# Key projections of the three later mixers: weight-stationary products over the joined high and low input, with the partial sums added outside PSUM

A Trainium2 kernel in raw Bass, reviewed for correctness before it was run.

## The reference

~~~python
import math
import jax, jax.numpy as jnp
from jax import lax
import numpy as np
D_MODEL = 1024
BATCH = 1
SEQ = 256
DEPTH = 2
D_FF = 2816
N_NORMS = 6
EPS = 1e-6
HEAD_DIM = 64
CONV_CH = 512
CONV_K = 31
SWA_HQ = 8
SWA_HKV = 2
SWA_G = SWA_HQ // SWA_HKV
WINDOW = 128
BLK = 128
FOX_H = 16
AB_IN = 2 * CONV_CH + SWA_HQ * HEAD_DIM + 2 * SWA_HKV * HEAD_DIM
AB_OUT = CONV_CH + SWA_HQ * HEAD_DIM
FOX_IN = 3 * FOX_H * HEAD_DIM + FOX_H
FOX_OUT = FOX_H * HEAD_DIM
NEG = -1e30
def _rmsnorm(x, g):
    xf = x.astype(jnp.float32)
    y = xf * lax.rsqrt(jnp.mean(xf * xf, axis=-1, keepdims=True) + EPS)
    return (y * g.astype(jnp.float32)).astype(x.dtype)
def _swiglu(x, wg, wu, wd):
    return (jax.nn.silu(x @ wg) * (x @ wu)) @ wd
def _alibi_slopes(n):
    return jnp.asarray([2.0 ** (-8.0 * (i + 1) / n) for i in range(n)], dtype=jnp.float32)
def _conv_module(u, gate, w, b, ln_g, ln_b):
    a = u * jax.nn.sigmoid(gate)
    y = lax.conv_general_dilated(
        a, w.reshape(CONV_K, 1, CONV_CH).astype(a.dtype),
        window_strides=(1,), padding=[(CONV_K - 1, 0)],
        dimension_numbers=("NWC", "WIO", "NWC"),
        feature_group_count=CONV_CH) + b
    yf = y.astype(jnp.float32)
    mu = jnp.mean(yf, axis=-1, keepdims=True)
    var = jnp.mean(jnp.square(yf - mu), axis=-1, keepdims=True)
    yf = (yf - mu) * lax.rsqrt(var + EPS) * ln_g.astype(jnp.float32) + ln_b.astype(jnp.float32)
    return jax.nn.silu(yf).astype(u.dtype)
def _swa_sinks(q, k, v, sinks):
    b, s, _, dh = q.shape
    nb = s // BLK
    qb = q.reshape(b, nb, BLK, SWA_HKV, SWA_G, dh)
    kb = k.reshape(b, nb, BLK, SWA_HKV, dh)
    vb = v.reshape(b, nb, BLK, SWA_HKV, dh)
    pad = ((0, 0), (1, 0), (0, 0), (0, 0), (0, 0))
    kk = jnp.concatenate([jnp.pad(kb, pad)[:, :-1], kb], axis=2)
    vv = jnp.concatenate([jnp.pad(vb, pad)[:, :-1], vb], axis=2)
    sc = jnp.einsum("bnqhgd,bnkhd->bnhgqk", qb, kk).astype(jnp.float32) / math.sqrt(dh)
    t_loc = jnp.arange(BLK)[:, None]
    s_loc = jnp.arange(2 * BLK)[None, :]
    dist = t_loc + BLK - s_loc
    valid = (dist >= 0) & (dist < WINDOW)
    mask = valid[None] & ((jnp.arange(nb)[:, None, None] > 0) | (s_loc >= BLK)[None])
    slopes = _alibi_slopes(SWA_HQ).reshape(SWA_HKV, SWA_G)
    sc = sc - slopes[:, :, None, None] * dist.astype(jnp.float32)
    sc = jnp.where(mask[None, :, None, None], sc, NEG)
    sink = jnp.broadcast_to(sinks.astype(jnp.float32).reshape(SWA_HKV, SWA_G)[None, None, :, :, None, None],
                            sc.shape[:-1] + (1,))
    p = jax.nn.softmax(jnp.concatenate([sc, sink], axis=-1), axis=-1)[..., :-1]
    o = jnp.einsum("bnhgqk,bnkhd->bnqhgd", p.astype(v.dtype), vv)
    return o.reshape(b, s, SWA_HQ * dh)
def _fox_attention(q, k, v, zf, b_f):
    b, s, h, dh = q.shape
    nb = s // BLK
    qh = q.transpose(0, 2, 1, 3)
    kh = k.transpose(0, 2, 1, 3)
    vh = v.transpose(0, 2, 1, 3)
    logf = jax.nn.log_sigmoid(zf.astype(jnp.float32) + b_f.astype(jnp.float32))
    c = jnp.cumsum(logf.transpose(0, 2, 1), axis=-1)
    key_pos = jnp.arange(s)
    def one_block(i):
        start = i * BLK
        qs = lax.dynamic_slice_in_dim(qh, start, BLK, axis=2)
        cs = lax.dynamic_slice_in_dim(c, start, BLK, axis=2)
        sc = jnp.einsum("bhqd,bhkd->bhqk", qs, kh).astype(jnp.float32) / math.sqrt(dh)
        sc = sc + cs[..., :, None] - c[..., None, :]
        tpos = start + jnp.arange(BLK)
        sc = jnp.where(tpos[:, None] >= key_pos[None, :], sc, NEG)
        p = jax.nn.softmax(sc, axis=-1)
        return jnp.einsum("bhqk,bhkd->bhqd", p.astype(vh.dtype), vh)
    o = lax.map(one_block, jnp.arange(nb))
    return o.transpose(1, 0, 3, 2, 4).reshape(b, s, h * dh)
def _mixer_even(h, w_in, conv_w, conv_b, ln_g, ln_b, sinks, w_out):
    b, s, _ = h.shape
    z = h @ w_in
    o0 = CONV_CH
    o1 = o0 + CONV_CH
    o2 = o1 + SWA_HQ * HEAD_DIM
    o3 = o2 + SWA_HKV * HEAD_DIM
    u, gate = z[..., :o0], z[..., o0:o1]
    q = z[..., o1:o2].reshape(b, s, SWA_HQ, HEAD_DIM)
    k = z[..., o2:o3].reshape(b, s, SWA_HKV, HEAD_DIM)
    v = z[..., o3:].reshape(b, s, SWA_HKV, HEAD_DIM)
    a_out = _conv_module(u, gate, conv_w, conv_b, ln_g, ln_b)
    b_out = _swa_sinks(q, k, v, sinks)
    return jnp.concatenate([a_out, b_out], axis=-1) @ w_out
def _mixer_odd(h, w_in, b_f, w_out):
    b, s, _ = h.shape
    z = h @ w_in
    hd = FOX_H * HEAD_DIM
    q = z[..., :hd].reshape(b, s, FOX_H, HEAD_DIM)
    k = z[..., hd:2 * hd].reshape(b, s, FOX_H, HEAD_DIM)
    v = z[..., 2 * hd:3 * hd].reshape(b, s, FOX_H, HEAD_DIM)
    zf = z[..., 3 * hd:]
    return _fox_attention(q, k, v, zf, b_f) @ w_out
def first_inputs(seed: int = 0) -> dict:
    key = jax.random.key(seed)
    ks = jax.random.split(key, 16)
    n_even = (DEPTH + 1) // 2
    n_odd = DEPTH // 2
    f32 = jnp.float32
    nrm = lambda k, shp, fan: jax.random.normal(k, shp, f32) * fan ** -0.5
    return {
        "x": jax.random.normal(ks[0], (BATCH, SEQ, D_MODEL), f32),
        "norm_g": 1.0 + 0.05 * jax.random.normal(ks[1], (DEPTH, N_NORMS, D_MODEL), f32),
        "ffn_w_gate": nrm(ks[2], (DEPTH, 2, D_MODEL, D_FF), D_MODEL),
        "ffn_w_up": nrm(ks[3], (DEPTH, 2, D_MODEL, D_FF), D_MODEL),
        "ffn_w_down": nrm(ks[4], (DEPTH, 2, D_FF, D_MODEL), D_FF),
        "ab_w_in": nrm(ks[5], (n_even, D_MODEL, AB_IN), D_MODEL),
        "conv_w": nrm(ks[6], (n_even, CONV_K, CONV_CH), CONV_K),
        "conv_b": 0.02 * jax.random.normal(ks[7], (n_even, CONV_CH), f32),
        "conv_ln_g": 1.0 + 0.05 * jax.random.normal(ks[8], (n_even, CONV_CH), f32),
        "conv_ln_b": 0.02 * jax.random.normal(ks[9], (n_even, CONV_CH), f32),
        "swa_sinks": 0.5 * jax.random.normal(ks[10], (n_even, SWA_HQ), f32),
        "ab_w_out": nrm(ks[11], (n_even, AB_OUT, D_MODEL), AB_OUT),
        "fox_w_in": nrm(ks[12], (n_odd, D_MODEL, FOX_IN), D_MODEL),
        "fox_b_f": jax.random.uniform(ks[13], (n_odd, FOX_H), f32, 1.0, 6.0),
        "fox_w_out": nrm(ks[14], (n_odd, FOX_OUT, D_MODEL), FOX_OUT),
    }
def first_block(x, norm_g, ffn_w_gate, ffn_w_up, ffn_w_down, ab_w_in, conv_w, conv_b,
              conv_ln_g, conv_ln_b, swa_sinks, ab_w_out, fox_w_in, fox_b_f, fox_w_out):
    for l in range(DEPTH):
        g = norm_g[l]
        h = _swiglu(_rmsnorm(x, g[0]), ffn_w_gate[l, 0], ffn_w_up[l, 0], ffn_w_down[l, 0])
        x = x + 0.5 * _rmsnorm(h, g[1])
        h = _rmsnorm(x, g[2])
        if l % 2 == 0:
            i = l // 2
            h = _mixer_even(h, ab_w_in[i], conv_w[i], conv_b[i], conv_ln_g[i], conv_ln_b[i],
                            swa_sinks[i], ab_w_out[i])
        else:
            i = l // 2
            h = _mixer_odd(h, fox_w_in[i], fox_b_f[i], fox_w_out[i])
        x = x + _rmsnorm(h, g[3])
        h = _swiglu(_rmsnorm(x, g[4]), ffn_w_gate[l, 1], ffn_w_up[l, 1], ffn_w_down[l, 1])
        x = x + 0.5 * _rmsnorm(h, g[5])
    return x
CHUNK = 64
N_A_LAYERS = DEPTH // 2
N_B_LAYERS = DEPTH - N_A_LAYERS
A_HEADS = 8
A_DQK = D_MODEL // 16
A_DV = D_MODEL // 8
A_QK = A_HEADS * A_DQK
A_V = A_HEADS * A_DV
A_IN = 2 * A_QK + 2 * A_V + 2 * A_HEADS
B_HEADS = 16
B_DH = D_MODEL // B_HEADS
B_DIM = B_HEADS * B_DH
LEFT_CHUNKS = 8
BAND = (LEFT_CHUNKS + 1) * CHUNK
MAX_REL = 256
N_REL = 2 * MAX_REL + 1
D_FF_2 = -(-8 * D_MODEL // (3 * 256)) * 256
NEG_INIT = -1e30
def rmsnorm(x, g):
    x32 = x.astype(jnp.float32)
    y = x32 * lax.rsqrt(jnp.mean(x32 * x32, axis=-1, keepdims=True) + EPS) * g.astype(jnp.float32)
    return y.astype(x.dtype)
def swiglu(h, w_gate, w_up, w_down):
    return (jax.nn.silu(h @ w_gate) * (h @ w_up)) @ w_down
def mlstm_mixer(h, w_in, b_gate, g_head, w_out):
    B, S, _ = h.shape
    nc = S // CHUNK
    proj = h @ w_in
    q = proj[..., :A_QK].astype(jnp.float32).reshape(B, S, A_HEADS, A_DQK)
    k = proj[..., A_QK:2 * A_QK].astype(jnp.float32).reshape(B, S, A_HEADS, A_DQK) * (A_DQK ** -0.5)
    v = proj[..., 2 * A_QK:2 * A_QK + A_V].astype(jnp.float32).reshape(B, S, A_HEADS, A_DV)
    o_pre = proj[..., 2 * A_QK + A_V:2 * A_QK + 2 * A_V]
    gates = proj[..., 2 * A_QK + 2 * A_V:].astype(jnp.float32) + b_gate.astype(jnp.float32)
    i_log = gates[..., :A_HEADS]
    f_log = jax.nn.log_sigmoid(gates[..., A_HEADS:])
    def to_chunks(t):
        return t.reshape(B, nc, CHUNK, A_HEADS, -1).transpose(1, 0, 3, 2, 4)
    def gate_chunks(t):
        return t.reshape(B, nc, CHUNK, A_HEADS).transpose(1, 0, 3, 2)
    tri = jnp.tril(jnp.ones((CHUNK, CHUNK), dtype=bool))
    def step(carry, xs):
        C, n, m = carry
        qc, kc, vc, ic, fc = xs
        b = jnp.cumsum(fc, axis=-1)
        logD = b[..., :, None] - b[..., None, :] + ic[..., None, :]
        logD = jnp.where(tri, logD, -jnp.inf)
        inter = b + m[..., None]
        m_j = jnp.maximum(inter, jnp.max(logD, axis=-1))
        D = jnp.exp(logD - m_j[..., None])
        w_inter = jnp.exp(inter - m_j)
        s = jnp.einsum('bhld,bhsd->bhls', qc, kc) * D
        num = jnp.einsum('bhls,bhsv->bhlv', s, vc) + w_inter[..., None] * jnp.einsum('bhvd,bhld->bhlv', C, qc)
        den = jnp.sum(s, axis=-1) + w_inter * jnp.einsum('bhd,bhld->bhl', n, qc)
        h_out = num / jnp.maximum(jnp.abs(den), jnp.exp(-m_j))[..., None]
        bL = b[..., -1]
        a = bL[..., None] - b + ic
        m_new = jnp.maximum(bL + m, jnp.max(a, axis=-1))
        wa = jnp.exp(a - m_new[..., None])
        decay = jnp.exp(bL + m - m_new)
        C_new = decay[..., None, None] * C + jnp.einsum('bhs,bhsv,bhsd->bhvd', wa, vc, kc)
        n_new = decay[..., None] * n + jnp.einsum('bhs,bhsd->bhd', wa, kc)
        return (C_new, n_new, m_new), h_out
    init = (jnp.zeros((B, A_HEADS, A_DV, A_DQK), jnp.float32),
            jnp.zeros((B, A_HEADS, A_DQK), jnp.float32),
            jnp.full((B, A_HEADS), NEG_INIT, jnp.float32))
    _, hs = lax.scan(step, init, (to_chunks(q), to_chunks(k), to_chunks(v),
                                  gate_chunks(i_log), gate_chunks(f_log)))
    hs = hs.transpose(1, 0, 3, 2, 4).reshape(B, S, A_HEADS, A_DV)
    hs = hs * lax.rsqrt(jnp.mean(hs * hs, axis=-1, keepdims=True) + EPS)
    hs = hs.reshape(B, S, A_V) * g_head.astype(jnp.float32)
    hs = jax.nn.sigmoid(o_pre.astype(jnp.float32)) * hs
    return hs.astype(h.dtype) @ w_out
def chunked_relpos_attention(h, w_q, rel_table, w_o, k_sh, v_sh):
    B, S, _ = h.shape
    nc = S // CHUNK
    q = (h @ w_q).reshape(B, S, B_HEADS, B_DH) * (B_DH ** -0.5)
    q_chunks = q.reshape(B, nc, CHUNK, B_HEADS, B_DH).transpose(1, 0, 2, 3, 4)
    pad = ((0, 0), (LEFT_CHUNKS * CHUNK, 0), (0, 0), (0, 0))
    k_pad = jnp.pad(k_sh, pad)
    v_pad = jnp.pad(v_sh, pad)
    qi = jnp.arange(CHUNK)[:, None]
    kj = jnp.arange(BAND)[None, :]
    dist = LEFT_CHUNKS * CHUNK + qi - kj
    rel_idx = jnp.clip(dist, -MAX_REL, MAX_REL) + MAX_REL
    bias = rel_table.astype(jnp.float32)[:, rel_idx]
    def one_chunk(args):
        c, qc = args
        start = c * CHUNK
        kb = lax.dynamic_slice_in_dim(k_pad, start, BAND, axis=1)
        vb = lax.dynamic_slice_in_dim(v_pad, start, BAND, axis=1)
        s = jnp.einsum('bqhd,bkhd->bhqk', qc, kb).astype(jnp.float32) + bias
        valid = (start - LEFT_CHUNKS * CHUNK + jnp.arange(BAND)) >= 0
        s = jnp.where(valid, s, -jnp.inf)
        p = jax.nn.softmax(s, axis=-1)
        return jnp.einsum('bhqk,bkhd->bqhd', p.astype(vb.dtype), vb)
    out = lax.map(one_chunk, (jnp.arange(nc), q_chunks))
    out = out.transpose(1, 0, 2, 3, 4).reshape(B, S, B_DIM)
    return out @ w_o
def second_inputs(seed: int = 0) -> dict:
    key = jax.random.key(seed)
    ks = jax.random.split(key, 20)
    nrm = jax.random.normal
    f32 = jnp.float32
    x = nrm(ks[0], (BATCH, SEQ, D_MODEL), f32)
    a_w_in = nrm(ks[1], (N_A_LAYERS, D_MODEL, A_IN), f32) * D_MODEL ** -0.5
    a_b_gate = jnp.concatenate([0.1 * nrm(ks[2], (N_A_LAYERS, A_HEADS), f32),
                                3.0 + 0.5 * nrm(ks[3], (N_A_LAYERS, A_HEADS), f32)], axis=-1)
    a_g_head = 1.0 + 0.05 * nrm(ks[4], (N_A_LAYERS, A_V), f32)
    a_w_out = nrm(ks[5], (N_A_LAYERS, A_V, D_MODEL), f32) * A_V ** -0.5
    b_w_q = nrm(ks[6], (N_B_LAYERS, D_MODEL, B_DIM), f32) * D_MODEL ** -0.5
    b_rel_bias = 0.1 * nrm(ks[7], (N_B_LAYERS, B_HEADS, N_REL), f32)
    b_w_o = nrm(ks[8], (N_B_LAYERS, B_DIM, D_MODEL), f32) * B_DIM ** -0.5
    kv_norm_g = 1.0 + 0.05 * nrm(ks[9], (D_MODEL,), f32)
    w_kv = nrm(ks[10], (D_MODEL, 2 * B_DIM), f32) * D_MODEL ** -0.5
    norm_mix_g = 1.0 + 0.05 * nrm(ks[11], (DEPTH, D_MODEL), f32)
    norm_ffn_g = 1.0 + 0.05 * nrm(ks[12], (DEPTH, D_MODEL), f32)
    ffn_w_gate = nrm(ks[13], (DEPTH, D_MODEL, D_FF_2), f32) * D_MODEL ** -0.5
    ffn_w_up = nrm(ks[14], (DEPTH, D_MODEL, D_FF_2), f32) * D_MODEL ** -0.5
    ffn_w_down = nrm(ks[15], (DEPTH, D_FF_2, D_MODEL), f32) * D_FF_2 ** -0.5
    final_norm_g = 1.0 + 0.05 * nrm(ks[16], (D_MODEL,), f32)
    return {"x": x, "a_w_in": a_w_in, "a_b_gate": a_b_gate, "a_g_head": a_g_head,
            "a_w_out": a_w_out, "b_w_q": b_w_q, "b_rel_bias": b_rel_bias, "b_w_o": b_w_o,
            "kv_norm_g": kv_norm_g, "w_kv": w_kv, "norm_mix_g": norm_mix_g,
            "norm_ffn_g": norm_ffn_g, "ffn_w_gate": ffn_w_gate, "ffn_w_up": ffn_w_up,
            "ffn_w_down": ffn_w_down, "final_norm_g": final_norm_g}
def second_block(x, a_w_in, a_b_gate, a_g_head, a_w_out, b_w_q, b_rel_bias, b_w_o,
              kv_norm_g, w_kv, norm_mix_g, norm_ffn_g, ffn_w_gate, ffn_w_up,
              ffn_w_down, final_norm_g):
    B, S, _ = x.shape
    h = x
    k_sh = None
    v_sh = None
    for l in range(DEPTH):
        if l == N_A_LAYERS:
            kv = rmsnorm(h, kv_norm_g) @ w_kv
            k_sh = kv[..., :B_DIM].reshape(B, S, B_HEADS, B_DH)
            v_sh = kv[..., B_DIM:].reshape(B, S, B_HEADS, B_DH)
        hn = rmsnorm(h, norm_mix_g[l])
        if l < N_A_LAYERS:
            h = h + mlstm_mixer(hn, a_w_in[l], a_b_gate[l], a_g_head[l], a_w_out[l])
        else:
            j = l - N_A_LAYERS
            h = h + chunked_relpos_attention(hn, b_w_q[j], b_rel_bias[j], b_w_o[j], k_sh, v_sh)
        h = h + swiglu(rmsnorm(h, norm_ffn_g[l]), ffn_w_gate[l], ffn_w_up[l], ffn_w_down[l])
    return rmsnorm(h, final_norm_g)
def setup_inputs(seed=0):
    out = dict(first_inputs(seed))
    for name, value in second_inputs(seed + 1).items():
        if name != "x":
            out[name + "_2"] = value
    return out
def reference(
    x, norm_g, ffn_w_gate, ffn_w_up, ffn_w_down, ab_w_in, conv_w, conv_b, conv_ln_g, conv_ln_b,
    swa_sinks, ab_w_out, fox_w_in, fox_b_f, fox_w_out, a_w_in_2, a_b_gate_2, a_g_head_2,
    a_w_out_2, b_w_q_2, b_rel_bias_2, b_w_o_2, kv_norm_g_2, w_kv_2, norm_mix_g_2, norm_ffn_g_2,
    ffn_w_gate_2, ffn_w_up_2, ffn_w_down_2, final_norm_g_2,
):
    x = first_block(
        x, norm_g, ffn_w_gate, ffn_w_up, ffn_w_down, ab_w_in, conv_w, conv_b, conv_ln_g,
        conv_ln_b, swa_sinks, ab_w_out, fox_w_in, fox_b_f, fox_w_out,
    )
    return second_block(
        x, a_w_in_2, a_b_gate_2, a_g_head_2, a_w_out_2, b_w_q_2, b_rel_bias_2, b_w_o_2,
        kv_norm_g_2, w_kv_2, norm_mix_g_2, norm_ffn_g_2, ffn_w_gate_2, ffn_w_up_2, ffn_w_down_2,
        final_norm_g_2,
    )
_drawn_inputs = setup_inputs
def setup_inputs(seed=0):
    import zlib
    import numpy as np
    out = dict(_drawn_inputs(seed))
    spreads = {}
    factors = {'a_g_head_2': 4.106, 'b_rel_bias_2': 8.0, 'kv_norm_g_2': 5.711}
    for name, (base, spread) in spreads.items():
        noise = np.random.default_rng([zlib.crc32(name.encode()), seed]).standard_normal(out[name].shape)
        drawn = base * np.exp(spread * noise) if base else spread * noise
        out[name] = __import__('jax').numpy.asarray(drawn.astype(out[name].dtype))
    for name, factor in factors.items():
        out[name] = (out[name] * factor).astype(out[name].dtype)
    return out
~~~

## The kernel before

This version passed the check below.

Parts that the change does not touch are left out, as marked.

~~~python
import itertools
from contextlib import ExitStack
import concourse.bass as bass
from concourse import mybir
F32 = mybir.dt.float32
F32R = mybir.dt.float32r
BF16 = mybir.dt.bfloat16
ALU = mybir.AluOpType
ACT = mybir.ActivationFunctionType
AX_X = mybir.AxisListType.X
P = 128
S = 256
T = S // P
D = 1024
KB = D // P
FF = 2816
FC = 256
NC = FF // FC
PIECE = 2048
RING = 3
CH = 512
CB = CH // P
TAPS = 31
EPS = 1e-6
NEG = -1e30
DH = 64
N_REL = 513
TABLES = "natural_log_exp_and_others"
SILU_TABLES = "silu_and_others"
SIGMOID_TABLES = "sigmoid_and_others"
SWA, FOX, MLSTM, REL = range(4)
HEADS = {SWA: 8, FOX: 16, MLSTM: 8, REL: 16}
PAIRS = {m: n // 2 for m, n in HEADS.items()}
PAIR0 = {SWA: 0, FOX: 4, MLSTM: 12, REL: 16}
AUG0 = {FOX: 0, MLSTM: 8}
AHEAD = {SWA: 2, FOX: 2, REL: 2}
RMASS0 = {FOX: 0, REL: PAIRS[FOX]}
EARLY = {FOX: "q1", REL: "q1"}
DECAYS = {"k0": (0,), "q0": (1, 2, 3)}
DECAY_BANK = (2, 4, 6, 4)
QK_BANK = (0, 2, 2, 6)
HS_BANK = 4
SEGMENTS = ((0, 0, 0), (P, 1, 0), (2 * P, 1, 1))
O_PAIR0 = {SWA: 0, FOX: 4, REL: 12}
O_BLOCK = {SWA: 4, FOX: 0, REL: 0}
GATES = {FOX: 0, MLSTM: 3}
LF_STEPS = 4
MAX_REL_1 = 256
N_CONST = 30
N_ONES = 5
PHASES = 4
TURNS = 8
PE_CB = 3
# ... lines 54 to 148 left out
def program(nc, A, out):
# ... lines 150 to 154 left out
    with ExitStack() as ctx:
        def sb(name, shape, dt=F32):
            return ctx.enter_context(nc.sbuf_tensor(name, shape, dt))
        def sem(name):
            return ctx.enter_context(nc.semaphore(name))
# ... lines 160 to 249 left out
        ps = ctx.enter_context(nc.psum_tensor("ps", [P, 8, 512], F32))
        y_bank = lambda t: ps[:, 2 * t:2 * t + 2, :]
        g_row = vt[0:1, 0, :]
        G_BANK = 0
        GU_BANKS = {0: (4, 6), 1: (5, 7)}
        GU_LAST, GU_LOOP = (4, 5), 4
        HT_BANK, R_BANK = 3, 2
# ... lines 257 to 285 left out
        gu_copied = sem("gu_copied")
        gu_summed = sem("gu_summed")
        gate_scaled = sem("gate_scaled")
        up_scaled = sem("up_scaled")
        silu_made = sem("silu_made")
        hid_made = sem("hid_made")
        border_hi_half = sem("border_hi_half")
        gu_first_half = sem("gu_first_half")
        gate_first_half = sem("gate_first_half")
        up_first_half = sem("up_first_half")
        silu_first_half = sem("silu_first_half")
        hid_first_half = sem("hid_first_half")
        ht_hi_first_half = sem("ht_hi_first_half")
        ht_lo_first_half = sem("ht_lo_first_half")
        r_diag_made = sem("r_diag_made")
        r_row_turned = sem("r_row_turned")
        r_row_made = sem("r_row_made")
        y_tile0 = sem("y_tile0")
        ht_turned = sem("ht_turned")
        ht_hi_made = sem("ht_hi_made")
        ht_lo_made = sem("ht_lo_made")
        gates_made = sem("gates_made")
        proj_read = sem("proj_read")
        proj_scaled = sem("proj_scaled")
        lf_made = sem("lf_made")
        aug_made = sem("aug_made")
        z_rows_made = sem("z_rows_made")
        by_32_made = sem("by_32_made")
        lf_step = sem("lf_step")
        conv_turned = sem("conv_turned")
        a_made = sem("a_made")
        a_turned = sem("a_turned")
        a_late_made = sem("a_late_made")
        glu_gated = sem("glu_gated")
        q_copied = sem("q_copied")
        v_swa_made = sem("v_swa_made")
        conv_ready = sem("conv_ready")
        conv_stands = sem("conv_stands")
        phases_padded = sem("phases_padded")
        conv_spread = sem("conv_spread")
        conv_summed = sem("conv_summed")
        conv_made = sem("conv_made")
        mean_made = sem("mean_made")
        centered = sem("centered")
        squared = sem("squared")
        var_made = sem("var_made")
        conv_rstd = sem("conv_rstd")
        conv_normed = sem("conv_normed")
        conv_hi = sem("conv_hi")
# ... lines 335 to 359 left out
        IN_W = {SWA: A["ab_w_in"][0], FOX: A["fox_w_in"][0], MLSTM: A["a_w_in_2"][0]}
        OUT_W = {SWA: A["ab_w_out"][0], FOX: A["fox_w_out"][0], MLSTM: A["a_w_out_2"][0],
                 REL: A["b_w_o_2"][0]}
        IN_COL = {(SWA, "a"): 0, (SWA, "q"): 2 * CH, (SWA, "kv"): 3 * CH,
# ... lines 364 to 371 left out
            w = (A["w_kv_2"] if part in "kv" else A["b_w_q_2"][0]) if m == REL else IN_W[m]
            return w, IN_COL[m, part] + (256 if part == "a" else 512) * at
        def next_splits(make):
            state = [0]
            def upto(last):
                while state[0] <= min(last, n_pieces - 1):
                    make(state[0])
                    state[0] += 1
            def skip_to(p):
                state[0] = p
            return upto, skip_to
        def landed(p):
            return 32 * (p // RING + (p % RING > 0))
        def first_part(n, k):
            w = ffn_weights(steps[1])[n]
            return raw[0][:, 512 * k + FC * n:512 * k + FC * (n + 1)], w[k * P:(k + 1) * P, 0:FC]
        def chunks_before(s):
            return sum(1 for x in steps[:steps.index(s)] if x["kind"] == "proj")
        def out_half(s, n):
            return (n // 2) ^ (s["mixer"] == SWA)
        def evacuated(n):
            chunks = [x["scaled"] for x in steps if x["kind"] == "proj"][:n]
            of = chunks[-1]
            return (proj_scaled if of else proj_read), sum(1 for c in chunks if c == of)
        r_by = lambda n: r_row[:, :].unsqueeze(1).to_broadcast([P, n, S])
        def o_bank(m, u):
            return 7 - u % 2 if m == SWA else 6 + u % 2
        MEAN_BANK, VAR_BANK = 1, 3
        CONV_BANKS = (6, 7, 6)
        def half_of(s):
            if s["mixer"] == MLSTM and s["what"] == "v1":
                return 6
            return 4 * (s["slot"] % 2)
        Z_BANK, SUMS_BANK = 2, 7
        def bank_reader(s):
            n = [x["chunk"] for x in steps if x["kind"] == "proj" and x["n"] and x["slot"] == s["slot"] - 1]
            return n[0] if n else 0
        n_z_ln = []
        def group_place(s, g):
            if s["kind"] == "mix":
                return g % 2, g // 2, 4 + g
            if s["kind"] == "again":
                return g % 2, g // 2, g
            if not s["at"]:
                return g // 2, g % 2, (5, 2, 7, 3)[g]
            return g // 2, g % 2, (5, 6, 5, 6)[g] if s["to_swa"] else (5, 6, 7, 5)[g]
        block = ctx.enter_context(nc.Block())
        @block.sync
        def _(sp):
            def piece(p, pairs, more=0):
# ... lines 422 to 424 left out
                for dst, src in pairs(raw[slot]):
                    sp.dma_start(dst, src).then_inc(raw_landed[slot], 16)
            def gate_up(wg, wu, c, half):
                def pairs(r):
# ... lines 429 to 455 left out
            for s in steps:
# ... lines 457 to 491 left out
                elif s["kind"] == "final":
                    for t in range(T):
                        sp.wait_ge(xn_made, 4 * n_pre + 2 * t + 2)
                        sp.dma_start(out[0, t * P:(t + 1) * P, :], xn[:, t, :]).then_inc(stored, 16)
            sp.wait_ge(stored, 16 * T)
        @block.gpsimd
        def _(pool):
# ... lines 499 to 530 left out
            def weigh(m):
                piece = [s["piece"] for s in steps if s["kind"] == "mix" and s["mixer"] == m][0] + 1
                raw_piece, hi_piece, lo_piece = (v[piece % RING] for v in (raw, w_hi, w_lo))
                for u in range(PAIRS[m]):
# ... lines 535 to 542 left out
                    if 2 <= u < 6:
                        part = slice(512 * (u - 2), 512 * (u - 1))
                        pool.wait_ge(hi_made, piece + 1)
                        pool.wait_ge(lo_made, piece)
                        ins = nc.gpsimd.tensor_tensor(lo_piece[:, part], raw_piece[:, part],
# ... lines 548 to 619 left out
        def _(act):
# ... lines 621 to 628 left out
            def hi(p, more=0, more_landed=0):
                slot = p % RING
                act.wait_ge(raw_landed[slot], landed(p) + more_landed)
                if p >= RING or not isinstance(more, int):
                    act.wait_ge(piece_used, p - RING + 1 + more)
                nc.scalar.copy(w_hi[slot][:, :], raw[slot][:, :]).then_inc(hi_made, 1)
            hi_upto, hi_skip = next_splits(hi)
            def border_hi(p, part):
                slot, cols = p % RING, slice(part * PIECE // 2, (part + 1) * PIECE // 2)
                act.wait_ge(raw_landed[slot], landed(p))
                act.wait_ge(piece_used, p - RING + 1)
                nc.scalar.copy(w_hi[slot][:, cols], raw[slot][:, cols]).then_inc(hi_made if part else border_hi_half, 1)
            def first_hi(k):
                part = slice(512 * k, 512 * (k + 1))
                act.wait_ge(first_landed[k], 32)
                nc.scalar.copy(w_hi[0][:, part], raw[0][:, part]).then_inc(first_hi_made if k < 3 else hi_made, 1)
            def root(src, ln, dst, eps_tile, made):
                linked()
# ... lines 647 to 713 left out
            def ffn(s):
                f, p = s["index"], s["piece"]
                def hidden_hi(src, dst):
                    nc.scalar.copy(dst[:, :, :], src).then_inc(ht_hi_made, 1)
                def chunk_(c, odd, more=0, more_landed=0, pieces=True, copy=False):
                    if copy:
                        act.wait_ge(piece_used, p + 4 + more)
                        nc.scalar.copy(gu_part, ps[:, GU_LOOP:GU_LOOP + 4, S:2 * S]).then_inc(gu_copied, 1)
                    act.wait_ge(gate_scaled, (NC - 1) * f + c)
                    nc.scalar.activation(sg[:, :, :], sg[:, :, :], ACT.Silu).then_inc(silu_made, 1)
# ... lines 724 to 737 left out
                act.wait_ge(r_row_turned, s["r"] + 1)
                nc.scalar.copy(r_row[:, :], ps[:, R_BANK, 0:S]).then_inc(r_row_made, 1)
                act.wait_ge(ht_turned, f + 1)
                hidden_hi(ps[:, HT_BANK, :].rearrange("p (k n) -> p k n", k=2), ht_hi[0])
# ... lines 742 to 746 left out
                for k in range(2):
# ... lines 748 to 750 left out
                    act.wait_ge(*((hid_made, (NC + 1) * (f + 1)) if k else (hid_first_half, f + 1)))
                    nc.scalar.copy(ht_hi[0][:, k, :], hid[:, k, :]).then_inc(ht_hi_made if k else ht_hi_first_half, 1)
                nc.scalar.preload_act_table_set(TABLES)
                end = p + 3 * NC
# ... lines 755 to 757 left out
            def proj(s):
                m, form, what, b0 = s["mixer"], s["form"], s["what"], half_of(s) if s["n"] else None
                last = s["piece"] + s["n"] - 1
                decays = DECAYS.get(what) if m == MLSTM else None
                if what == "o0":
                    nc.scalar.preload_act_table_set(SIGMOID_TABLES)
                after = steps[steps.index(s) + 1]
                if s["n"] == 2:
                    if after["kind"] == "again":
                        hi_upto(last + RING - 2)
                        turn(after, 0, 1)
                    hi_upto(last + (0 if what == EARLY.get(m) else 1 if decays and what == "k0" else RING - 1 -
                                    (m == MLSTM and what == "v1")))
                    if after["kind"] == "again":
                        turn(after, 2, 3)
                if what == EARLY.get(m):
                    for u in range(AHEAD[m]):
                        probs(m, u)
                    hi_upto(last + RING - 1)
                if decays:
                    for u in decays:
                        probs(m, u)
                    hi_upto(last + RING - 1)
                if s.get("spread"):
                    act.wait_ge(r_row_turned, s["r"] + 1)
                    nc.scalar.copy(r_row[:, :], ps[:, b0 + 2, 0:S]).then_inc(r_row_made, 1)
                if s["scaled"]:
                    if after["kind"] == "proj":
                        hi_upto(last + RING)
                    return
                if m == MLSTM and what == "v1":
                    turned_probs(m, 0)
                    hi_upto(last + RING - 1)
                    turned_probs(m, 1)
                    pair_squares(0)
                    pair_squares(1)
                if s["n"]:
                    act.wait_ge(piece_used, last + 1)
                if s.get("first") and s.get("defer"):
                    act.wait_ge(rstd_made, T * (s["stat"] + 1))
                if form == "token":
                    at = 512 * int(what[1])
                    for t in range(T):
                        if what[0] == "v":
                            done = nc.scalar.mul(vt[:, t, at:at + 512], ps[:, b0 + t, :], rstd[:, t:t + 1])
                        else:
                            done = nc.scalar.activation(o_gate[:, t, at:at + 512], ps[:, b0 + t, :], ACT.Sigmoid,
                                                        scale=rstd[:, t:t + 1])
                elif form == "gates":
                    act.wait_ge(gates_made, GATES[m] + 1)
                    linked()
                    nc.scalar.copy(z_rows, ps[:, Z_BANK, 0:S]).then_inc(z_rows_made, 1)
                    hi_upto(last + RING)
                    act.wait_ge(gates_made, GATES[m] + 2)
# ... lines 812 to 827 left out
            def proj_swa(s):
                what, b0, last = s["what"], half_of(s), s["piece"] + s["n"] - 1
                if s["form"] == "glu":
# ... lines 831 to 838 left out
                    else:
                        act.wait_ge(r_row_turned, s["r"] + 1)
                        nc.scalar.copy(r_row[:, :], ps[:, b0 + 2, 0:S]).then_inc(r_row_made, 1)
                        act.wait_ge(a_turned, 1)
                        nc.scalar.copy(a_late[:, 0, :], ps[:, 3, 0:S]).then_inc(a_late_made, 1)
                        hi_upto(last + RING - 1)
                    act.wait_ge(piece_used, last + 1)
# ... lines 846 to 893 left out
            def turned_probs(m, u):
                bank = QK_BANK[u] if m == MLSTM else 4
                act.wait_ge(prob_turned, PAIR0[m] + u + 1)
                nc.scalar.copy(prob_t[u % 2][:, :, :], ps[:, bank:bank + 2, 0:3 * P]).then_inc(prob_t_made, 1)
            def values_hi(m, u):
                act.wait_ge(o_made, PAIR0[m] + u + 1)
                nc.scalar.copy(xt_hi[:, O_BLOCK[m] + u, :], ps[:, o_bank(m, u), 0:S]).then_inc(o_hi_made, 1)
            def mix(s):
                m = s["mixer"]
# ... lines 903 to 922 left out
            def mix_swa(s):
# ... lines 924 to 936 left out
                for g, two in enumerate(twos):
                    act.wait_ge(centered, g + 1)
                    nc.scalar.activation(a_sq[:, two, :], a_in[:, two, :], ACT.Square).then_inc(squared, 1)
                values_hi(SWA, 2)
                values_hi(SWA, 3)
# ... lines 942 to 946 left out
                for g, two in enumerate(twos):
# ... lines 948 to 952 left out
                    linked()
                    nc.scalar.copy(xt_hi[:, two, :], a_sq[:, two, :]).then_inc(conv_hi, 1)
                nc.scalar.preload_act_table_set(TABLES)
                hi_upto(p + RING)
# ... lines 957 to 1004 left out
        def _(dve):
# ... lines 1006 to 1013 left out
            def lo(p, more=0):
                slot = p % RING
                dve.wait_ge(hi_made, p + 1 + more)
                nc.vector.tensor_tensor(w_lo[slot][:, :], raw[slot][:, :], w_hi[slot][:, :].bitcast(F32),
                                        ALU.subtract).then_inc(lo_made, 1)
            lo_upto, lo_skip = next_splits(lo)
            def border_lo(p, part):
                slot, cols = p % RING, slice(part * PIECE // 2, (part + 1) * PIECE // 2)
                dve.wait_ge(*((hi_made, p + 1) if part else (border_hi_half, borders.index(p) + 1)))
                ins = nc.vector.tensor_tensor(w_lo[slot][:, cols], raw[slot][:, cols],
                                              w_hi[slot][:, cols].bitcast(F32), ALU.subtract)
                if part:
                    ins.then_inc(lo_made, 1)
            def first_lo():
                for k in range(4):
                    part = slice(512 * k, 512 * (k + 1))
                    dve.wait_ge(*((first_hi_made, k + 1) if k < 3 else (hi_made, 1)))
                    ins = nc.vector.tensor_tensor(w_lo[0][:, part], raw[0][:, part], w_hi[0][:, part].bitcast(F32),
                                                  ALU.subtract)
# ... lines 1033 to 1038 left out
            def post_half(s, t, half):
                y, xh = ps[:, 2 * t + half, :], half_cols(x, t, half)
                if s["g"] is None:
                    if t == 0:
                        dve.wait_ge(y_tile0, s["y"] + 1)
                    else:
                        dve.wait_ge(piece_used, s["piece"])
                    nc.vector.tensor_tensor(xh, y, xh, ALU.add).then_inc(x_added, 1)
                    return
                dve.wait_ge(prstd_made, T * s["at_normed"] + t + 1)
# ... lines 1049 to 1052 left out
                dve.wait_ge(normed_y, 4 * s["at_normed"] + 2 * t + half + 1)
                nc.vector.tensor_tensor(xh, xh, half_cols(xn, t, half), ALU.add).then_inc(x_added, 1)
            def pre_half(s, t, half):
                if s["at"]:
# ... lines 1057 to 1079 left out
            def turn(s, *groups):
                for g in groups:
# ... lines 1082 to 1084 left out
                    nc.vector.tensor_tensor(xt_lo[place], ps[:, bank, :].rearrange("p (k n) -> p k n", k=4),
                                            xt_hi[place].bitcast(F32), ALU.subtract).then_inc(xt_lo_made, 1)
            def norms(s):
                p, post = s["piece"], s["post"]
# ... lines 1089 to 1122 left out
            def ffn(s):
# ... lines 1124 to 1128 left out
                def chunk_(c, odd, more=0):
# ... lines 1130 to 1132 left out
                    for n, dst in enumerate((sg, hid)):
# ... lines 1134 to 1136 left out
                        nc.vector.tensor_tensor(dst[:, :, :], ps[:, two, 0:S], gu_part[:, 2 * n:2 * n + 2, :],
                                                ALU.add).then_inc(gu_summed, 1)
                    for n, (dst, scaled) in enumerate(((sg, gate_scaled), (hid, up_scaled))):
                        dve.wait_ge(gu_summed, summed + n + 1)
# ... lines 1141 to 1187 left out
            def taps(first, last):
# ... lines 1189 to 1200 left out
                if last == TAPS:
                    dve.wait_ge(conv_made, TAPS)
                    nc.vector.tensor_tensor(acc[:, 0, :], acc[:, 0, :], acc_odd, ALU.add).then_inc(conv_made, 1)
            def proj_swa(s):
                what, b0, last = s["what"], half_of(s), s["piece"] + s["n"] - 1
# ... lines 1206 to 1233 left out
                elif what == "q0":
# ... lines 1235 to 1237 left out
                    dve.wait_ge(r_row_made, s["r"] + 1)
                    nc.vector.tensor_tensor(qs[:, 0:4, :], qs[:, 0:4, :], r_by(4), ALU.mult).then_inc(proj_scaled, 1)
                    lo_upto(last + RING)
                else:
# ... lines 1242 to 1244 left out
            def proj(s):
# ... lines 1246 to 1260 left out
                if decays:
                    lo_upto(last + 1)
                    for u in decays:
                        if u == 3:
                            lo_upto(last + RING - 1)
                        tops(m, u)
                if m == MLSTM and what == "v1":
                    lo_upto(last)
                    normalise(m, 0)
                    normalise(m, 1)
                    lo_upto(last + 1)
                    hs(0)
                    lo_upto(last + RING - 1)
                    hs(1)
                    gated(0)
                if s.get("first"):
                    dve.wait_ge(rstd_made, T * (s["stat"] + 1))
                    diagonals()
                if s["scaled"]:
                    lo_upto(last + (1 if what == EARLY.get(m) or decays else RING - 1))
                    blocks, at = ps[:, half_of(s):half_of(s) + 4, 0:S], 4 * int(what[1])
                    dve.wait_ge(piece_used, last + 1)
                    dve.wait_ge(r_row_made, s["r"] + 1)
                    if what[0] == "k":
                        ins = nc.vector.tensor_tensor(kt[:, at:at + 4, :], blocks, r_by(4), ALU.mult)
                    else:
                        ins = nc.vector.scalar_tensor_tensor(out=qs[:, at:at + 4, :], in0=blocks, scalar=DH ** -0.5,
                                                             in1=r_by(4), op0=ALU.mult, op1=ALU.mult)
                    ins.then_inc(proj_scaled, 1)
                if what != EARLY.get(m) and not (m == MLSTM and what == "q0"):
                    lo_upto(last + RING - (after["kind"] != "proj"))
                if form == "gates":
                    base = LF_STEPS * (m == MLSTM)
                    dve.wait_ge(*evacuated(s["chunk"] + 1))
                    dve.wait_ge(zw_landed, 32 * (1 + (m == MLSTM)))
                    for t in range(T):
                        ins = nc.vector.tensor_tensor(z[:, t, :], z[:, t, :], z_bias[:, :], ALU.add)
                    ins.then_inc(lf_step, 1)
                    dve.wait_ge(lf_step, base + 1)
                    nc.vector.scalar_tensor_tensor(out=z_neg[:, :, :], in0=z[:, :, :], scalar=-1.0, in1=z[:, :, :],
                                                   op0=ALU.mult, op1=ALU.min).then_inc(lf_step, 1)
                    n_f, f0 = (16, 0) if m == FOX else (8, 8)
                    lf_rows, ig_rows = (v[:, :, :].rearrange("p t (e r) -> p t e r", e=2) for v in (lf, ig))
                    by_pair = lambda v, c0, n: v[:, :, c0:c0 + n].rearrange("p t (j e) -> p t e j", e=2)
                    if m == MLSTM:
                        for part in range(3):
                            ins = nc.vector.tensor_copy(ig_rows[:, :, :, 8 * part:8 * part + 4], by_pair(z, 0, 8))
                        for sign in range(2):
                            ins = nc.vector.memset(lf_rows[:, :, :, 24 * sign:24 * sign + 8], 0.0)
# ... lines 1310 to 1459 left out
            def conv_block(b):
                dve.wait_ge(conv_summed, b + 1)
                at = CB - PE_CB + b
                nc.vector.tensor_scalar(acc[:, at, :], ps[:, CONV_BANKS[b], 0:S], conv_cols[:, at, TAPS:TAPS + 1],
                                        None, ALU.add).then_inc(conv_made, 1)
            def gated(half):
                dve.wait_ge(hs_made, T * 4 * (half + 1))
# ... lines 1467 to 1471 left out
            def normalise(m, u):
# ... lines 1473 to 1494 left out
                if m in (FOX, REL):
                    nc.vector.reciprocal(rmass[:, two, :], mass[:, two, :]).then_inc(rmass_made, 1)
                    return
                link(nc.vector.tensor_tensor(mass2[:, two, :], mass[:, two, :], em[:, two, :], ALU.add))
# ... lines 1499 to 1562 left out
        def _(pe):
# ... lines 1564 to 1623 left out
            def first_product(s, banks, tile0):
                p, pre = s["piece"], steps[steps.index(s) - 1]
                turn_at = 4 * s["after_turn"]
                def blocks(t, half, part, low=False, start=False, stop=False):
                    w = (w_lo if low else w_hi)[(p + half) % RING]
                    for k in range(4):
# ... lines 1630 to 1633 left out
                for t in range(T):
                    pe.wait_ge(xt_hi_made, turn_at + 2 * t + 1)
                    pe.wait_ge(hi_made, p + 1)
                    blocks(t, 0, 0, start=True)
                    turn(pre, 2 * t + 1)
# ... lines 1639 to 1644 left out
                    pe.wait_ge(xt_hi_made, turn_at + 2 * t + 2)
                    pe.wait_ge(hi_made, p + 2)
                    blocks(t, 1, 0)
                    if t == 0:
# ... lines 1649 to 1665 left out
            def opening_product(s, banks):
                pre = steps[steps.index(s) - 1]
                def blocks(t, half, part, low=False, start=False, stop=False):
                    w = (w_lo if low else w_hi)[half]
                    for k in range(4):
                        if start:
                            pe.wait_ge(*((first_hi_made, k + 1) if k < 3 else (hi_made, 1)))
                        ins = nc.tensor.matmul(ps[:, banks[t], :], x_blocks(4 * half + k, t)[part],
                                               w[:, 512 * k:512 * (k + 1)], start=start and k == 0,
# ... lines 1675 to 1688 left out
                pe.wait_ge(xt_lo_made, 3)
                blocks(1, 0, 1).then_inc(piece_used, 1)
                pe.wait_ge(hi_made, 2)
                pe.wait_ge(xt_hi_made, 4)
                for t in range(T):
# ... lines 1694 to 1697 left out
                split(1)
                blocks(0, 1, 0, low=True, stop=True).then_inc(gu_tile0, 1)
                blocks(1, 1, 0, low=True, stop=True).then_inc(piece_used, 1)
            def rows_of_root(s, bank):
                pe.wait_ge(r_diag_made, s["r"] + 1)
# ... lines 1703 to 1706 left out
            def ffn(s):
                f, p = s["index"], s["piece"]
                def last_gate_up(q):
                    for half in range(2):
# ... lines 1711 to 1722 left out
                        ins.then_inc(piece_used, 1)
                def gate_up(q, more=0, first=False):
                    groups = ((1, 3), (0, 2)) if first else ((0, 1, 2, 3),)
                    for half in range(2):
                        slot = (q + half) % RING
                        col = lambda k, b: slice(512 * k + b * P, 512 * k + (b + 1) * P)
                        pe.wait_ge(hi_made, q + half + 1 + more)
                        for group in groups:
                            if first and half == 0 and 0 in group:
# ... lines 1732 to 1740 left out
                        if first and half == 0:
                            rows_between()
                def down_block(q, k, t, odd, start=False, stop=False, between=None):
                    h = (slice(None), k, slice(t * P, (t + 1) * P))
                    col = [slice(k * D + n * 512, k * D + (n + 1) * 512) for n in range(2)]
                    return threes([(ps[:, 2 * t + n, :], ht_hi[odd][h], ht_lo[odd][h], w_hi[q % RING][:, col[n]],
                                    w_lo[q % RING][:, col[n]], start and k == 0, stop and k == 1)
                                   for n in range(2)], between=between)
                def down(chunk, q, odd, more=0, start=False):
                    pe.wait_ge(ht_lo_made, f * NC + chunk + 1)
                    split(q, more)
# ... lines 1752 to 1793 left out
                down_block(q + 1, 1, 1, 0, stop=True,
                           between=(lambda: turn(pre, 0)) if pre["kind"] == "pre" else None).then_inc(piece_used, 1)
            def z_by_token(m):
                pe.wait_ge(by_32_made, 1)
# ... lines 1798 to 1802 left out
            def proj(s):
# ... lines 1804 to 1831 left out
                        o = ps[:, SUMS_BANK, t * P:(t + 1) * P]
                        ins = nc.tensor.matmul(o, lf[:, t, :], upper[:, :], start=True, stop=last and t == 0)
                        if t == 1:
                            ins = nc.tensor.matmul(o, lf[:, 0, :], ones[:, :], start=False, stop=last)
                        if m == MLSTM:
                            ins = nc.tensor.matmul(o, ig[:, t, :], ident[:, :], start=False, stop=True)
                    ins.then_inc(gates_made, 1)
                elif form == "both":
                    split(p)
                    slot = p % RING
                    wh, wl = (w[slot][:, :].rearrange("p (k n) -> p k n", k=KB) for w in (w_hi, w_lo))
                    for kb in range(KB):
                        ends = (kb == 0, kb == KB - 1)
                        three(ps[:, b0, 0:S], xt_hi[:, kb, :], xt_lo[:, kb, :], wh[:, kb, 0:P], wl[:, kb, 0:P],
                              *ends, stands="w")
                        for t in range(T):
                            ins = three(ps[:, b0 + 2 + t, 0:P], *x_blocks(kb, t), wh[:, kb, P:2 * P],
                                        wl[:, kb, P:2 * P], *ends)
                    ins.then_inc(piece_used, 1)
                else:
                    if m == MLSTM and what in ("q0", "v1"):
                        pe.wait_ge(prob_made, PAIR0[m] + (1 if what == "q0" else 3))
                    for half in range(2):
                        slot = (p + half) % RING
                        split(p + half)
                        by_two = twice and half == 0
                        if twice and half == 1:
                            pe.wait_ge(xt_lo_made, 4 * (s["after_turn"] + 1))
                        for two, k in ((two, k) for two in ((0, 2) if by_two else (0,)) for k in range(4)):
                            if two and k == 0:
                                pe.wait_ge(xt_lo_made, 4 * (s["after_turn"] + 1))
                            kb = 4 * half + k
                            ends = (kb == 0, kb == KB - 1)
                            cols = slice(512 * k, 512 * (k + 1))
                            wh, wl = w_hi[slot][:, cols], w_lo[slot][:, cols]
                            if form in ("token", "glu"):
                                ins = threes([(ps[:, b0 + t, :], *x_blocks(kb, t), wh, wl, *ends)
                                              for t in range(T)])
                                if kb == 1 and steps[steps.index(s) - 1]["form"] == "gates":
                                    z_by_token(m)
                            else:
                                ins = threes([(ps[:, b0 + b, 0:S], xt_hi[:, kb, :], xt_lo[:, kb, :],
                                               wh[:, b * P:(b + 1) * P], wl[:, b * P:(b + 1) * P], *ends)
                                              for b in range(two, two + 2 if by_two else 4)], stands="w")
                            if m == MLSTM and (half, k) != (0, 3):
                                pairs_inside(s, half, k)
                        ins.then_inc(piece_used, 1)
                        if half == 0 and s.get("spread"):
                            rows_of_root(s, b0 + 2)
                        if half == 0 and what == "a1":
                            turn_glu(0, (ps[:, 2, 0:S], ps[:, 3, 0:S]))
                        if half == 0 and what == "q0" and m == SWA:
                            turn_glu(1, (ps[:, 7, 0:S], ps[:, 7, S:2 * S]))
                        if half == 0 and after["kind"] == "again":
                            pe.wait_ge(*evacuated(s["chunk"]))
                            turn(after, 0, 1, 2, 3)
                        if half == 0 and what == EARLY.get(m):
                            pe.wait_ge(*evacuated(s["chunk"]))
                            for u in range(AHEAD[m]):
                                scores(m, u)
                        if m == MLSTM and half == 0:
                            pairs_inside(s, 0, 3)
            def pairs_inside(s, half, k):
                at = (s["what"], half, k)
                if at in (("k0", 0, 3), ("q0", 0, 3), ("v1", 0, 1)):
                    pe.wait_ge(*evacuated(s["chunk"]))
                if at == ("k0", 0, 3):
                    scores(MLSTM, 0)
                elif at == ("q0", 0, 3):
                    scores(MLSTM, 1)
                    scores(MLSTM, 2)
                elif at == ("q0", 1, 2):
                    scores(MLSTM, 3)
                elif at == ("v1", 0, 1):
                    qk(0)
                    qk(1)
                elif at == ("v1", 0, 2):
                    turn_probs(s, 0)
                elif at == ("v1", 0, 3):
                    values(MLSTM, 0)
                    turn_probs(s, 1)
                elif at == ("v1", 1, 0):
                    values(MLSTM, 1)
            def conv_block(b):
                if b == 0:
                    pe.wait_ge(conv_spread, 16 * 4 * PHASES)
                    pe.wait_ge(v_swa_made, 1)
# ... lines 1919 to 1968 left out
            def qk(u):
                if u == 2:
                    pe.wait_ge(prob_t_made, PAIR0[MLSTM] + 2)
                products(qs[:, u, :], kt[:, u, :], QK_BANK[u], True, True).then_inc(qk_made, 1)
            def scores(m, u):
                n, kb = PAIR0[m] + u, 0 if m == SWA else u
# ... lines 1975 to 1992 left out
                if m == MLSTM:
                    products(aug_h[u % 2], aug_k, bank0, False, True).then_inc(scores_made, 1)
                    return
                ins = products(qs[:, u, :], kt[:, kb, :], bank0, m == REL, m != FOX)
# ... lines 1997 to 2040 left out
            def mix(s):
                m = s["mixer"]
                U = PAIRS[m]
# ... lines 2044 to 2078 left out
            def late_low(o, p, half, t, x_first):
                w_high, w_low = (v[p % RING] for v in (w_hi, w_lo))
                passes = [(0, w_high), (1, w_high), (0, w_low)] if x_first else [(0, w_high), (0, w_low), (1, w_high)]
                pe.wait_ge(hi_made, p + 1)
                for n, (part, w) in enumerate(passes):
                    if w is w_low:
# ... lines 2085 to 2154 left out
_INS = ["x", "norm_g", "ffn_w_gate", "ffn_w_up", "ffn_w_down", "ab_w_in", "conv_w", "conv_b",
# ... lines 2156 to 2159 left out
def kernel(**inputs):
# ... lines 2161 to 2165 left out
    for name in _INS:
        a = _np.ascontiguousarray(inputs[name])
        arrays[f"in_{name}_dram"] = a
        args[name] = nc.dram_tensor(f"in_{name}_dram", a.shape, mybir.dt.from_np(a.dtype),
                                    kind="ExternalInput").ap()
    out = nc.dram_tensor("out_0_dram", (1, S, D), F32, kind="ExternalOutput").ap()
# ... lines 2172 to 2175 left out
~~~

## The change

The key chunks of the FOX, MLSTM and REL projections stop issuing three separate split products. The high weights stay in the array while the high and low halves of the turned input stream past as one 512-column operand, and the low weights then add their product into the first 256 columns. ScalarE copies the second 256 columns of the four banks to SBUF. VectorE adds the first 256 columns to that copy and multiplies by the row of reciprocal roots into `kt`, much as the feed-forward gate and up products already do.

~~~diff
--- before.py
+++ after.py
@@ -306,8 +306,10 @@
         ht_lo_made = sem("ht_lo_made")
         gates_made = sem("gates_made")
         proj_read = sem("proj_read")
         proj_scaled = sem("proj_scaled")
+        keys_copied = sem("keys_copied")
+        keys_summed = sem("keys_summed")
         lf_made = sem("lf_made")
         aug_made = sem("aug_made")
         z_rows_made = sem("z_rows_made")
         by_32_made = sem("by_32_made")
@@ -392,8 +394,12 @@
         def evacuated(n):
             chunks = [x["scaled"] for x in steps if x["kind"] == "proj"][:n]
             of = chunks[-1]
             return (proj_scaled if of else proj_read), sum(1 for c in chunks if c == of)
+        key_chunks = [s for s in steps if s["kind"] == "proj" and s["form"] == "feature" and s["what"][0] == "k"]
+        def keys_part(s):
+            v = shared[:, 0:4 * S] if s["mixer"] == REL else xn[:, 0, :]
+            return v.rearrange("p (b n) -> p b n", b=4)
         r_by = lambda n: r_row[:, :].unsqueeze(1).to_broadcast([P, n, S])
         def o_bank(m, u):
             return 7 - u % 2 if m == SWA else 6 + u % 2
         MEAN_BANK, VAR_BANK = 1, 3
@@ -781,8 +787,11 @@
                 if s.get("spread"):
                     act.wait_ge(r_row_turned, s["r"] + 1)
                     nc.scalar.copy(r_row[:, :], ps[:, b0 + 2, 0:S]).then_inc(r_row_made, 1)
                 if s["scaled"]:
+                    if s in key_chunks:
+                        act.wait_ge(piece_used, last + 1)
+                        nc.scalar.copy(keys_part(s), ps[:, b0:b0 + 4, S:2 * S]).then_inc(keys_copied, 1)
                     if after["kind"] == "proj":
                         hi_upto(last + RING)
                     return
                 if m == MLSTM and what == "v1":
@@ -1281,9 +1290,13 @@
                     blocks, at = ps[:, half_of(s):half_of(s) + 4, 0:S], 4 * int(what[1])
                     dve.wait_ge(piece_used, last + 1)
                     dve.wait_ge(r_row_made, s["r"] + 1)
                     if what[0] == "k":
-                        ins = nc.vector.tensor_tensor(kt[:, at:at + 4, :], blocks, r_by(4), ALU.mult)
+                        n = key_chunks.index(s) + 1
+                        dve.wait_ge(keys_copied, n)
+                        nc.vector.tensor_tensor(keys_part(s), blocks, keys_part(s), ALU.add).then_inc(keys_summed, 1)
+                        dve.wait_ge(keys_summed, n)
+                        ins = nc.vector.tensor_tensor(kt[:, at:at + 4, :], keys_part(s), r_by(4), ALU.mult)
                     else:
                         ins = nc.vector.scalar_tensor_tensor(out=qs[:, at:at + 4, :], in0=blocks, scalar=DH ** -0.5,
                                                              in1=r_by(4), op0=ALU.mult, op1=ALU.mult)
                     ins.then_inc(proj_scaled, 1)
@@ -1852,13 +1865,17 @@
                     if m == MLSTM and what in ("q0", "v1"):
                         pe.wait_ge(prob_made, PAIR0[m] + (1 if what == "q0" else 3))
                     for half in range(2):
                         slot = (p + half) % RING
-                        split(p + half)
                         by_two = twice and half == 0
+                        if s in key_chunks:
+                            ins = keys_half(b0, p, half)
+                        else:
+                            split(p + half)
                         if twice and half == 1:
                             pe.wait_ge(xt_lo_made, 4 * (s["after_turn"] + 1))
-                        for two, k in ((two, k) for two in ((0, 2) if by_two else (0,)) for k in range(4)):
+                        steps_of_half = () if s in key_chunks else range(4)
+                        for two, k in ((two, k) for two in ((0, 2) if by_two else (0,)) for k in steps_of_half):
                             if two and k == 0:
                                 pe.wait_ge(xt_lo_made, 4 * (s["after_turn"] + 1))
                             kb = 4 * half + k
                             ends = (kb == 0, kb == KB - 1)
@@ -1890,8 +1907,20 @@
                             for u in range(AHEAD[m]):
                                 scores(m, u)
                         if m == MLSTM and half == 0:
                             pairs_inside(s, 0, 3)
+            def keys_half(b0, p, half):
+                slot = (p + half) % RING
+                col = lambda k, b: slice(512 * k + b * P, 512 * k + (b + 1) * P)
+                pe.wait_ge(hi_made, p + half + 1)
+                for k, b in itertools.product(range(4), range(4)):
+                    nc.tensor.matmul(ps[:, b0 + b, :], w_hi[slot][:, col(k, b)], xt[:, 4 * half + k, :],
+                                     start=half + k == 0, stop=False)
+                split(p + half)
+                for k, b in itertools.product(range(4), range(4)):
+                    ins = nc.tensor.matmul(ps[:, b0 + b, 0:S], w_lo[slot][:, col(k, b)], xt_hi[:, 4 * half + k, :],
+                                           start=False, stop=half == 1 and k == 3)
+                return ins
             def pairs_inside(s, half, k):
                 at = (s["what"], half, k)
                 if at in (("k0", 0, 3), ("q0", 0, 3), ("v1", 0, 1)):
                     pe.wait_ge(*evacuated(s["chunk"]))
~~~

## The check

The check is the build for the chip, then a run in the instruction-level simulator with its race detector on. The run must end, and the outputs must be finite and agree with the reference within bounds. The ways it can end:

A. it passes
B. a data race: two accesses to the same memory (SBUF, PSUM or DRAM) that nothing orders, a PSUM bank conflict among them
C. a semaphore race: a wait that different increments can meet, or an increment or clear that is not ordered with a wait and can change what the wait sees
D. deadlock or hang: instructions wait on each other for ever, whether the build finds the cycle, the simulator stops, or the run times out
E. NaN or inf turns up in an output or on the way
F. wrong values: finite, but they differ from the reference by more than the check allows
G. a read of memory that was never written or still holds another tile's data, or an access out of bounds
H. the build refuses the kernel: no space, an operand or instruction that the hardware rules do not allow, or a check of the builder such as low-precision accumulation
I. the chip stops the program with an error

## The review, before the run

**Arithmetic and PSUM groups.** In `keys_half`, columns 0:S collect w_hi·x_hi + w_lo·x_hi and columns S:2S collect w_hi·x_lo. These are the old three terms. `start=half + k == 0` is true once per bank, on a write of all 512 columns, so nothing stale is accumulated. A 512-column fp32 output is exactly one bank. The feed-forward path already reads `ps[..., S:2 * S]` and sums the same way, so the layout of `xt` is plausible.

**Bank ownership.** ScalarE reads S:2S after `act.wait_ge(piece_used, last + 1)`. VectorE reads 0:S only after `dve.wait_ge(keys_copied, n)`, so the two engines never share a bank at one time. `proj_scaled` comes last, so `evacuated(...)` still covers both reads before the banks are reused.

**Counts.** `key_chunks` should hold FOX k0 and k1, MLSTM k0, and REL k0 and k1. `keys_copied` and `keys_summed` rise once for each, in step order, and each wait names the chunk's own number. The same-engine add and multiply are ordered by `keys_summed`.

**Deadlock.** ScalarE reaches the copy without needing the VectorE evacuation of the same chunk. For MLSTM k0, `probs` and `tops` come before the copy on their engines, and `pairs_inside(s, 0, 3)` is still called after the emptied loop. No cycle was found.

**Input readiness.** `keys_half` does not wait on `xt_lo_made`. Key chunks follow a token chunk that already used the low half on TensorE, so this looks safe.

**Scratch against other users.** `xn` has been turned before FOX and MLSTM reach their keys. REL still needs `xn` for the second turn, hence `shared`. The full layout of `shared` is not visible.

**Scratch against itself (least trust).** `keys_part(s)` gives FOX k0 and FOX k1 the same bytes, `xn[:, 0, :]`. VectorE reads them twice for k0, in the add and in the multiply. ScalarE overwrites them for k1. Something must order those reads before that write.

Let L be the last piece of FOX k0, so k1 owns pieces L+1 and L+2.
- ScalarE at k1 waits for its `hi` conversions and `piece_used >= L+3`. It never waits on `keys_summed` or `proj_scaled`.
- TensorE raises `piece_used` to L+3 after both halves of k1. Those need high and low weights through L+2.
- VectorE at k0 runs `lo_upto(last + ... RING - 1)`, which is L+2, before it waits for k0's products and evacuates them. Both low pieces of k1 are therefore released before the reads in question.
- k1 uses the other half of PSUM (`4 * (s["slot"] % 2)`), so its bank wait concerns the chunk before k0.
- ScalarE's `hi(L+3)` and `hi(L+4)` need raw slots freed by low pieces L and L+1, which also precede the evacuation.

No visible path leads from k0's VectorE reads to k1's ScalarE write. In time the reads probably come first, but no semaphore says so. The feed-forward loop gets this ordering from reuse of the same banks, whereas here the banks alternate.

If k1 is the chunk before the "again" step, REL is protected: TensorE there waits `evacuated(s["chunk"])` before the second turn, and hence before k1's second half. MLSTM has one key chunk. FOX is exposed if its k0 and k1 are adjacent. That order is in omitted lines, but it fits `EARLY` naming q1. An order such as k0, q0, k1 would close the gap through bank reuse.

**Other risks.** The form name "feature" is not visible and an empty `key_chunks` would stop the build at `index`. Some other live use of `shared[:, 0:4*S]` is possible.

Chances: A 0.33, B 0.53, C 0.02, D 0.03, E 0.01, F 0.04, G 0.02, H 0.02, I 0.00.
Forecast: B

## The result

The version failed with a data race.

~~~text
RaceCondition: Single-core race (core 0)
WRITE(xn) without proper synchronization with prior op READ(xn) which is DVE instruction #515, but this WRITE is only synchronized with DVE instructions through #513.
Prior Instruction I-3423 : DVE TensorTensor wait:S[keys_summed]>=1 out=[dt.float32@kt_set:[[2048, 128], [1, 1024]]] in=[dt.float32@xn_set:[[2048, 128], [1, 1024]], dt.float32@r_row_set:[[256, 128], [0, 4], [1, 256]]] op=AluOpType.mult  update:S[proj_scaled]++1
Current Instruction I-1615 : ACT TensorCopy wait:S[piece_used]>=118 out=[dt.float32@xn_set:[[2048, 128], [1, 1024]]] in=[dt.float32@ps_set+2304:[[4096, 128], [512, 4], [1, 256]]]  update:S[keys_copied]++1
~~~

## The repair

A later version passed the same check. Against the failing version:

~~~diff
--- before.py
+++ after.py
@@ -784,18 +784,19 @@
                     for u in decays:
                         probs(m, u)
                     hi_upto(last + RING - 1)
                 if s.get("spread"):
                     act.wait_ge(r_row_turned, s["r"] + 1)
                     nc.scalar.copy(r_row[:, :], ps[:, b0 + 2, 0:S]).then_inc(r_row_made, 1)
                 if s["scaled"]:
                     if s in key_chunks:
                         act.wait_ge(piece_used, last + 1)
+                        act.wait_ge(*evacuated(s["chunk"]))
                         nc.scalar.copy(keys_part(s), ps[:, b0:b0 + 4, S:2 * S]).then_inc(keys_copied, 1)
                     if after["kind"] == "proj":
                         hi_upto(last + RING)
                     return
                 if m == MLSTM and what == "v1":
                     turned_probs(m, 0)
                     hi_upto(last + RING - 1)
                     turned_probs(m, 1)
                     pair_squares(0)
~~~

## Why

**The fault.** `keys_part(s)` chooses the scratch by mixer alone: `v = shared[:, 0:4 * S] if s["mixer"] == REL else xn[:, 0, :]`. Both FOX key chunks therefore use the same 1024 columns of `xn`. VectorE uses them twice for a chunk, once in the add and again in `ins = nc.vector.tensor_tensor(kt[:, at:at + 4, :], keys_part(s), r_by(4), ALU.mult)`. ScalarE writes them for the next chunk right after `act.wait_ge(piece_used, last + 1)`. That wait says TensorE has finished the new chunk. It does not say VectorE has finished with the old one.

**Placing the two instructions.** The prior instruction waits for `keys_summed` at 1 and writes `kt` from offset 0, so it is the multiply of the first key chunk, a k0. The current instruction reads `ps_set+2304`. Since 2304 = 4 · 512 + 256, this is banks 4 to 7, columns S:2S, so the chunk uses the upper half of PSUM. Its wait for `piece_used` at 118 gives `last` = 117.

Assume 33 pieces for each feed-forward, two for each 512-column chunk, one for the 256-column key and value chunk of SWA, and four for an output product. FOX then starts at piece 33 + 7 + 4 + 33 + 33 = 110. Two value chunks take 110–113, k0 takes 114–115 and k1 takes 116–117. That fits both 118 and the alternate bank half. The piece layout is in omitted lines, so this count is a consistency check.

**Why nothing orders them.** Let L = 115, the last piece of k0.

1. At k0, VectorE first runs `lo_upto(last + (1 if what == EARLY.get(m) or decays else RING - 1))`. This makes the low weights through piece 117.
2. Only then does it add and multiply for k0.
3. TensorE can finish k1 once its banks are free and the high and low weights of 116 and 117 exist. k1 writes the half of PSUM that k0 does not use, so k0's evacuation does not hold it back.
4. ScalarE sees `piece_used` at 118 and copies into `xn[:, 0, :]`.

Through TensorE, ScalarE learns of VectorE's work up to the low weights of piece 117. If that subtraction is #513, the add is #514 and the multiply #515, which matches "only synchronized with DVE instructions through #513". The tool prints no text for #513 or #514, so those two names are inferred. The add's access would be unordered for the same reason, though the tool names only the multiply.

**The repair.** One line is added: `act.wait_ge(*evacuated(s["chunk"]))`. `evacuated(n)` takes the last of the first n projection chunks and returns its semaphore and count. For k1 that chunk is k0, which is scaled, so the wait is on `proj_scaled`. The raced multiply carries exactly that increment: "update:S[proj_scaled]++1". ScalarE now starts its write only after the last read of the old contents.

This is a cure, since the wait rests on completion of the reader itself. It adds no cycle here, because k0's multiply needs k0's products, `r_row_made`, k0's own copy and sum, and the low weights through piece 117 that VectorE makes first; ScalarE's share of these, the high weights through 117 included, comes before k1's copy in its order. The repaired version passed the check. No other line changed.

**Not settled.** Whether REL's two key chunks also needed the wait is not shown. TensorE's wait before the "again" turn may already order them. Giving FOX k1 a different scratch would also remove this reuse (not run).

## On a chip

It could do harm. The Trainium skill's page "Trainium Architecture — The Big Picture" says engines run in parallel and that unsynchronised access to the same memory is a real hazard, so ScalarE could replace k0's sums with k1's partial sums before VectorE multiplies them into `kt`, giving wrong keys that nothing in the kernel would report. From the code, k1's matmuls probably leave VectorE enough time in most runs; no chip run is shown.

## The review in hindsight

The review chose B and named the cause before the run. The deciding step was to treat the scratch as a single slot used by successive chunks: "VectorE reads them twice for k0, in the add and in the multiply. ScalarE overwrites them for k1." It then listed what ScalarE waits for at k1 and traced each wait back to VectorE. The telling point was that `lo_upto(last + ... RING - 1)` releases both low pieces of k1 before VectorE evacuates k0. The tool's "through #513" against #515 fits that trace.

It also saw why the ordering of the feed-forward loop does not carry over: "here the banks alternate". The condition it left open for this race was "FOX is exposed if its k0 and k1 are adjacent". The order is in omitted lines, so leaving it open was fair. The wait for 118 and the read at bank 4 later fit adjacency. No real flaw decided anything.

## What to carry to other kernels

When a change adds an SBUF scratch to a pipeline whose PSUM halves alternate, check the scratch separately: the bank's double buffering does not protect a buffer that has only one copy. For each refill, find what proves that the last reader of the old contents has finished, such as a wait on the semaphore that it raises. A wait that the new data is ready does not by itself say that the old reader has finished, and a chain through a third engine covers none of the reader's work that comes after the increment that engine waited for.
